# Moving part of the feed-forward operand preparation (the second block of h2 differences and two weight sums) from GpSimd to the vector engine

A Trainium2 kernel in raw Bass, reviewed for correctness before it was run.

## The reference

~~~python
import jax, jax.numpy as jnp
from jax import lax
import numpy as np
D_MODEL = 1024
BATCH = 1
SEQ = 1024
DEPTH = 1
DEC_BATCH = 8
DEC_SEQ = 1
PAST_LEN = 1024
PAGE_SIZE = 128
MIX_WIDTH = D_MODEL
HEAD_DIM = 64
CONV_A_WIDTH = MIX_WIDTH // 4
CONV_A_KERNEL = 31
H_DELTA = (3 * MIX_WIDTH) // (8 * HEAD_DIM)
H_FOX = (3 * MIX_WIDTH) // (8 * HEAD_DIM)
DELTA_WIDTH = H_DELTA * HEAD_DIM
FOX_WIDTH = H_FOX * HEAD_DIM
SHORT_CONV = 4
DELTA_CHUNK = 64
Q_BLOCK = 128
FORGET_BIAS_INIT = 2.0
D_FF = ((-(-8 * D_MODEL // 3) + 255) // 256) * 256
SPLITS = [
    CONV_A_WIDTH,
    2 * CONV_A_WIDTH,
    2 * CONV_A_WIDTH + 3 * DELTA_WIDTH,
    2 * CONV_A_WIDTH + 4 * DELTA_WIDTH,
    2 * CONV_A_WIDTH + 4 * DELTA_WIDTH + H_DELTA,
    2 * CONV_A_WIDTH + 4 * DELTA_WIDTH + 2 * H_DELTA,
    2 * CONV_A_WIDTH + 4 * DELTA_WIDTH + 2 * H_DELTA + 3 * FOX_WIDTH,
]
N_IN = SPLITS[-1] + H_FOX
kernel_name = 'hymba_conformer_gdn_fox_step'
def rmsnorm(x, g, eps=1e-6):
    xf = x.astype(jnp.float32)
    y = xf * lax.rsqrt(jnp.mean(xf * xf, axis=-1, keepdims=True) + eps)
    return (y * g.astype(jnp.float32)).astype(x.dtype)
def layernorm(x, g, b, eps=1e-5):
    xf = x.astype(jnp.float32)
    mu = jnp.mean(xf, axis=-1, keepdims=True)
    xc = xf - mu
    var = jnp.mean(xc * xc, axis=-1, keepdims=True)
    return (xc * lax.rsqrt(var + eps) * g.astype(jnp.float32) + b.astype(jnp.float32)).astype(x.dtype)
def l2norm(x, eps=1e-6):
    xf = x.astype(jnp.float32)
    return xf * lax.rsqrt(jnp.sum(xf * xf, axis=-1, keepdims=True) + eps)
def causal_dwconv(x, buf, w):
    width = w.shape[0]
    x_ext = jnp.concatenate([buf.astype(x.dtype), x], axis=1)
    y = lax.conv_general_dilated(
        x_ext, w.astype(x.dtype)[:, None, :], window_strides=(1,), padding='VALID',
        dimension_numbers=('NWC', 'WIO', 'NWC'), feature_group_count=x.shape[-1])
    return y, x_ext[:, x_ext.shape[1] - (width - 1):]
def gated_delta_rule(q, k, v, g, beta, s0):
    B, T, H, Dk = q.shape
    Dv = v.shape[-1]
    C = DELTA_CHUNK
    n = -(-T // C)
    pad = n * C - T
    def chunks(a):
        a = a.astype(jnp.float32)
        a = jnp.pad(a, [(0, 0), (0, pad)] + [(0, 0)] * (a.ndim - 2))
        a = a.reshape((B, n, C) + a.shape[2:])
        return jnp.moveaxis(a, (1, 3), (0, 2))
    qc = chunks(q) * (Dk ** -0.5)
    kc, vc, gc, bc = chunks(k), chunks(v), chunks(g), chunks(beta)
    gcum = jnp.cumsum(gc, axis=-1)
    idx = jnp.arange(C)
    causal = idx[:, None] >= idx[None, :]
    strict = idx[:, None] > idx[None, :]
    decay = jnp.exp(jnp.where(causal, gcum[..., :, None] - gcum[..., None, :], -jnp.inf))
    kb = kc * bc[..., None]
    lower = jnp.where(strict, jnp.einsum('nbhid,nbhjd->nbhij', kb, kc) * decay, 0.0)
    eye = jnp.eye(C, dtype=jnp.float32)
    tmat = lax.linalg.triangular_solve(lower + eye, jnp.broadcast_to(eye, lower.shape),
                                       left_side=True, lower=True, unit_diagonal=True)
    u = tmat @ (vc * bc[..., None])
    w = tmat @ (kb * jnp.exp(gcum)[..., None])
    qk = jnp.where(causal, jnp.einsum('nbhid,nbhjd->nbhij', qc, kc) * decay, 0.0)
    def step(S, xs):
        q_i, k_i, u_i, w_i, qk_i, g_i = xs
        v_new = u_i - jnp.einsum('bhck,bhkv->bhcv', w_i, S)
        o_i = (jnp.einsum('bhck,bhkv->bhcv', q_i * jnp.exp(g_i)[..., None], S)
               + jnp.einsum('bhij,bhjv->bhiv', qk_i, v_new))
        g_last = g_i[..., -1]
        S = (S * jnp.exp(g_last)[..., None, None]
             + jnp.einsum('bhck,bhcv->bhkv', k_i * jnp.exp(g_last[..., None] - g_i)[..., None], v_new))
        return S, o_i
    S, o = lax.scan(step, s0.astype(jnp.float32), (qc, kc, u, w, qk, gcum))
    o = jnp.moveaxis(o, (0, 2), (1, 3)).reshape(B, n * C, H, Dv)[:, :T]
    return o, S
def forgetting_attention(q, k_all, v_all, logf_all, past_len):
    B, T, H, D = q.shape
    S = k_all.shape[1]
    ck = jnp.moveaxis(jnp.cumsum(logf_all.astype(jnp.float32), axis=1), 2, 1)
    qb = Q_BLOCK if T % Q_BLOCK == 0 else T
    nb = T // qb
    q_blocks = jnp.moveaxis(q.reshape(B, nb, qb, H, D), 1, 0)
    cq_blocks = jnp.moveaxis(ck[:, :, past_len:].reshape(B, H, nb, qb), 2, 0)
    kpos = jnp.arange(S)
    scale = D ** -0.5
    def block(args):
        qi, cqi, bi = args
        s = jnp.einsum('bqhd,bkhd->bhqk', qi, k_all).astype(jnp.float32) * scale
        s = s + cqi[..., :, None] - ck[:, :, None, :]
        qpos = past_len + bi * qb + jnp.arange(qb)
        s = jnp.where(kpos[None, :] <= qpos[:, None], s, -jnp.inf)
        p = jax.nn.softmax(s, axis=-1)
        return jnp.einsum('bhqk,bkhd->bqhd', p.astype(v_all.dtype), v_all)
    out = lax.map(block, (q_blocks, cq_blocks, jnp.arange(nb)))
    return jnp.moveaxis(out, 0, 1).reshape(B, T, H, D)
def trunk_layer(x, p, l, buf_a, buf_b, s_delta, past_k, past_v, past_logf):
    B, T, _ = x.shape
    h = rmsnorm(x, p['g_pre_mix'][l])
    proj = h @ p['w_in'][l]
    a_val, a_gate, qkv_b, z_b, beta_raw, alpha_raw, qkv_c, f_raw = jnp.split(proj, SPLITS, axis=-1)
    u = a_val * jax.nn.sigmoid(a_gate)
    ca, new_buf_a = causal_dwconv(u, buf_a, p['conv_a_w'][l])
    y_a = jax.nn.silu(layernorm(ca + p['conv_a_b'][l], p['ln_a_g'][l], p['ln_a_b'][l]))
    cb, new_buf_b = causal_dwconv(qkv_b, buf_b, p['conv_b_w'][l])
    cb = jax.nn.silu(cb).reshape(B, T, 3, H_DELTA, HEAD_DIM)
    beta = jax.nn.sigmoid(beta_raw.astype(jnp.float32))
    g = -jnp.exp(p['a_log'][l].astype(jnp.float32)) * jax.nn.softplus(
        alpha_raw.astype(jnp.float32) + p['dt_bias'][l].astype(jnp.float32))
    o_d, new_s = gated_delta_rule(l2norm(cb[:, :, 0]), l2norm(cb[:, :, 1]), cb[:, :, 2], g, beta, s_delta)
    y_b = rmsnorm(o_d, p['norm_b_g'][l]) * jax.nn.silu(
        z_b.reshape(B, T, H_DELTA, HEAD_DIM).astype(jnp.float32))
    y_b = y_b.reshape(B, T, DELTA_WIDTH).astype(x.dtype)
    qkv = qkv_c.reshape(B, T, 3, H_FOX, HEAD_DIM)
    qf, kf, vf = qkv[:, :, 0], qkv[:, :, 1], qkv[:, :, 2]
    logf = jax.nn.log_sigmoid((f_raw + p['f_bias'][l]).astype(jnp.float32))
    k_all = jnp.concatenate([past_k.astype(kf.dtype), kf], axis=1)
    v_all = jnp.concatenate([past_v.astype(vf.dtype), vf], axis=1)
    logf_all = jnp.concatenate([past_logf.astype(jnp.float32), logf], axis=1)
    o_f = forgetting_attention(qf, k_all, v_all, logf_all, past_k.shape[1])
    y_c = o_f.reshape(B, T, FOX_WIDTH).astype(x.dtype)
    mix = jnp.concatenate([y_a, y_b, y_c], axis=-1) @ p['w_out'][l]
    x = x + rmsnorm(mix, p['g_post_mix'][l])
    h = rmsnorm(x, p['g_pre_ffn'][l])
    f = (jax.nn.silu(h @ p['w_gate'][l]) * (h @ p['w_up'][l])) @ p['w_down'][l]
    x = x + rmsnorm(f, p['g_post_ffn'][l])
    return x, (kf, vf, logf, new_buf_a, new_buf_b, new_s)
def setup_inputs(seed: int = 0) -> dict:
    key = jax.random.key(seed)
    ks = jax.random.split(key, 32)
    n_pages = PAST_LEN // PAGE_SIZE
    n_phys = (DEC_BATCH * n_pages * 5) // 4
    def nrm(k, shape, s):
        return jax.random.normal(k, shape, jnp.float32) * s
    x_prompt = nrm(ks[0], (BATCH, SEQ, D_MODEL), 1.0)
    x_sample = nrm(ks[1], (DEC_BATCH, DEC_SEQ, D_MODEL), 1.0)
    cache_k = nrm(ks[2], (DEPTH, n_phys, PAGE_SIZE, H_FOX, HEAD_DIM), 1.0)
    cache_v = nrm(ks[3], (DEPTH, n_phys, PAGE_SIZE, H_FOX, HEAD_DIM), 1.0)
    cache_logf = jax.nn.log_sigmoid(FORGET_BIAS_INIT + nrm(ks[4], (DEPTH, n_phys, PAGE_SIZE, H_FOX), 1.0))
    page_table = jax.random.permutation(ks[5], n_phys)[: DEC_BATCH * n_pages].reshape(
        DEC_BATCH, n_pages).astype(jnp.int32)
    state_conv_a = nrm(ks[6], (DEPTH, DEC_BATCH, CONV_A_KERNEL - 1, CONV_A_WIDTH), 0.5)
    state_conv_b = nrm(ks[7], (DEPTH, DEC_BATCH, SHORT_CONV - 1, 3 * DELTA_WIDTH), 1.0)
    state_delta = nrm(ks[8], (DEPTH, DEC_BATCH, H_DELTA, HEAD_DIM, HEAD_DIM), 0.1)
    w_in = nrm(ks[9], (DEPTH, D_MODEL, N_IN), D_MODEL ** -0.5)
    conv_a_w = nrm(ks[10], (DEPTH, CONV_A_KERNEL, CONV_A_WIDTH), CONV_A_KERNEL ** -0.5)
    conv_a_b = nrm(ks[11], (DEPTH, CONV_A_WIDTH), 0.02)
    ln_a_g = 1.0 + nrm(ks[12], (DEPTH, CONV_A_WIDTH), 0.05)
    ln_a_b = nrm(ks[13], (DEPTH, CONV_A_WIDTH), 0.02)
    conv_b_w = nrm(ks[14], (DEPTH, SHORT_CONV, 3 * DELTA_WIDTH), SHORT_CONV ** -0.5)
    a_log = jnp.log(jax.random.uniform(ks[15], (DEPTH, H_DELTA), jnp.float32, 1.0, 16.0))
    dt = jax.random.uniform(ks[16], (DEPTH, H_DELTA), jnp.float32, 0.001, 0.1)
    dt_bias = jnp.log(jnp.expm1(dt))
    norm_b_g = 1.0 + nrm(ks[17], (DEPTH, HEAD_DIM), 0.05)
    f_bias = FORGET_BIAS_INIT + nrm(ks[18], (DEPTH, H_FOX), 0.1)
    w_out = nrm(ks[19], (DEPTH, MIX_WIDTH, D_MODEL), MIX_WIDTH ** -0.5)
    g_pre_mix = 1.0 + nrm(ks[20], (DEPTH, D_MODEL), 0.05)
    g_post_mix = 1.0 + nrm(ks[21], (DEPTH, D_MODEL), 0.05)
    g_pre_ffn = 1.0 + nrm(ks[22], (DEPTH, D_MODEL), 0.05)
    g_post_ffn = 1.0 + nrm(ks[23], (DEPTH, D_MODEL), 0.05)
    w_gate = nrm(ks[24], (DEPTH, D_MODEL, D_FF), D_MODEL ** -0.5)
    w_up = nrm(ks[25], (DEPTH, D_MODEL, D_FF), D_MODEL ** -0.5)
    w_down = nrm(ks[26], (DEPTH, D_FF, D_MODEL), D_FF ** -0.5)
    return {
        'x_prompt': x_prompt, 'x_sample': x_sample,
        'cache_k': cache_k, 'cache_v': cache_v, 'cache_logf': cache_logf, 'page_table': page_table,
        'state_conv_a': state_conv_a, 'state_conv_b': state_conv_b, 'state_delta': state_delta,
        'w_in': w_in, 'conv_a_w': conv_a_w, 'conv_a_b': conv_a_b, 'ln_a_g': ln_a_g, 'ln_a_b': ln_a_b,
        'conv_b_w': conv_b_w, 'a_log': a_log, 'dt_bias': dt_bias, 'norm_b_g': norm_b_g, 'f_bias': f_bias,
        'w_out': w_out, 'g_pre_mix': g_pre_mix, 'g_post_mix': g_post_mix, 'g_pre_ffn': g_pre_ffn,
        'g_post_ffn': g_post_ffn, 'w_gate': w_gate, 'w_up': w_up, 'w_down': w_down,
    }
def reference(x_prompt, x_sample, cache_k, cache_v, cache_logf, page_table, state_conv_a, state_conv_b,
              state_delta, w_in, conv_a_w, conv_a_b, ln_a_g, ln_a_b, conv_b_w, a_log, dt_bias, norm_b_g,
              f_bias, w_out, g_pre_mix, g_post_mix, g_pre_ffn, g_post_ffn, w_gate, w_up, w_down):
    p = dict(w_in=w_in, conv_a_w=conv_a_w, conv_a_b=conv_a_b, ln_a_g=ln_a_g, ln_a_b=ln_a_b,
             conv_b_w=conv_b_w, a_log=a_log, dt_bias=dt_bias, norm_b_g=norm_b_g, f_bias=f_bias,
             w_out=w_out, g_pre_mix=g_pre_mix, g_post_mix=g_post_mix, g_pre_ffn=g_pre_ffn,
             g_post_ffn=g_post_ffn, w_gate=w_gate, w_up=w_up, w_down=w_down)
    B = x_prompt.shape[0]
    Bd = x_sample.shape[0]
    n_pages = page_table.shape[1]
    past_len = n_pages * PAGE_SIZE
    dt = x_prompt.dtype
    zero_buf_a = jnp.zeros((B, CONV_A_KERNEL - 1, CONV_A_WIDTH), dt)
    zero_buf_b = jnp.zeros((B, SHORT_CONV - 1, 3 * DELTA_WIDTH), dt)
    zero_s = jnp.zeros((B, H_DELTA, HEAD_DIM, HEAD_DIM), jnp.float32)
    empty_kv = jnp.zeros((B, 0, H_FOX, HEAD_DIM), dt)
    empty_logf = jnp.zeros((B, 0, H_FOX), jnp.float32)
    xp, xs = x_prompt, x_sample
    prompt_states, sample_states = [], []
    for l in range(DEPTH):
        xp, sp = trunk_layer(xp, p, l, zero_buf_a, zero_buf_b, zero_s, empty_kv, empty_kv, empty_logf)
        prompt_states.append(sp)
        past_k = cache_k[l][page_table].reshape(Bd, past_len, H_FOX, HEAD_DIM)
        past_v = cache_v[l][page_table].reshape(Bd, past_len, H_FOX, HEAD_DIM)
        past_logf = cache_logf[l][page_table].reshape(Bd, past_len, H_FOX)
        xs, ss = trunk_layer(xs, p, l, state_conv_a[l], state_conv_b[l], state_delta[l],
                             past_k, past_v, past_logf)
        sample_states.append(ss)
    k_p, v_p, logf_p, conv_a_p, conv_b_p, delta_p = [jnp.stack(t) for t in zip(*prompt_states)]
    k_s, v_s, logf_s, conv_a_s, conv_b_s, delta_s = [jnp.stack(t) for t in zip(*sample_states)]
    return (xp, xs, k_p, v_p, logf_p, conv_a_p, conv_b_p, delta_p,
            k_s, v_s, logf_s, conv_a_s, conv_b_s, delta_s)
_drawn_inputs = setup_inputs
def setup_inputs(seed=0):
    import zlib
    import numpy as np
    out = dict(_drawn_inputs(seed))
    spreads = {}
    factors = {'conv_a_b': 3.082, 'ln_a_b': 5.624}
    for name, (base, spread) in spreads.items():
        noise = np.random.default_rng([zlib.crc32(name.encode()), seed]).standard_normal(out[name].shape)
        drawn = base * np.exp(spread * noise) if base else spread * noise
        out[name] = __import__('jax').numpy.asarray(drawn.astype(out[name].dtype))
    for name, factor in factors.items():
        out[name] = (out[name] * factor).astype(out[name].dtype)
    return out
~~~

## The kernel before

This version passed the check below.

Parts that the change does not touch are left out, as marked.

~~~python
from contextlib import ExitStack
import concourse.bass as bass
import numpy as np
from concourse import mybir
F32 = mybir.dt.float32
F32R = mybir.dt.float32r
I32 = mybir.dt.int32
ALU = mybir.AluOpType
ACT = mybir.ActivationFunctionType
AX_X = mybir.AxisListType.X
P = 128
D = 1024
SEQ = 1024
NS = 8
T = SEQ + NS
KD = D // P
NG = 3
TG = T // NG
NT = 12
TT = T // NT
HD = 64
H = 6
PAIRS = H // 2
DW = H * HD
CA = 256
KA = 31
KB = 4
DFF = 2816
NF = DFF // P
NC = SEQ // P
PAGE = 128
NPAGE = 8
NPHYS = 80
COL_BETA = 2 * CA + 4 * DW
COL_QC = COL_BETA + 2 * H
COL_VC = COL_QC + 2 * DW
N_IN = COL_VC + DW + H
NV = DW + 3 * H
FIRST_TILES = COL_BETA // P
QC_TILES = 2 * DW // P
NPROJ = FIRST_TILES + QC_TILES
T_A, T_GATE, T_QB, T_KB, T_VB, T_Z, T_QC, T_KC = 0, 2, 4, 7, 10, 13, 16, 19
NEG = -1e30
SCALE = HD ** -0.5
RMS_EPS = 1e-6
LN_EPS = 1e-5
G_PRE_MIX, G_POST_MIX, G_PRE_FFN, G_POST_FFN, CONV_A_B, LN_G, LN_B, CONV_A_W = 0, 8, 16, 24, 32, 34, 36, 38
N_COLS_A = 38 + 2 * KA
CONV_B_W, NORM_B_G = 0, KB * 9
N_COLS_B = NORM_B_G + 1
BASE = 16512
O_CONST = BASE
O_VTOK = O_CONST + 16640
O_PROJ = O_VTOK + 9 * NV * 4 + 24
O_H = O_PROJ + NPROJ * T * 4
O_W = O_H + 2 * KD * T * 4
O_END = 229344
COLS = KD * T * 4
O_FOX = O_END - 3 * NS * NPAGE * H * 4 - 1024
KV_BYTES = NPAGE * DW * 4
O_TAIL_KV = O_FOX - KV_BYTES
# ... lines 62 to 72 left out
def semaphores(nc, ctx, *names):
    got = [nc.alloc_semaphore(n) for n in names]
# ... lines 75 to 113 left out
def fox_sample_tensors(nc, m):
# ... lines 115 to 128 left out
    m.logf_in = nc.alloc_semaphore("fs_logf_in")
# ... lines 130 to 145 left out
def output_weights(nc, m):
# ... lines 147 to 157 left out
    m.o_in = [nc.alloc_semaphore(f"mo_o_in{k}") for k in range(KD)]
    m.o_hi_cut, m.o_lo_cut = nc.alloc_semaphore("mo_o_hi_cut"), nc.alloc_semaphore("mo_o_lo_cut")
# ... lines 160 to 226 left out
class WeightRing:
    def __init__(self, nc, ctx, tag, off):
        at = nc.alloc_sbuf_tensor_at
        self.raw = [at(f"{tag}_raw{s}", [P, KD, P], F32, offset=off + s * 4096) for s in range(2)]
        self.lo = [at(f"{tag}_wlo{s}", [P, KD, P], F32R, offset=off + s * 4096) for s in range(2)]
        self.hi = [at(f"{tag}_whi{s}", [P, KD, P], F32R, offset=off + 8192 + s * 4096) for s in range(2)]
        self.end = off + 16384
def load_norm_rows(nc, m, h_hi, h_lo):
    with Phase(nc) as ctx:
# ... lines 236 to 239 left out
        off = O_PROJ
        raw = at("wv_raw", [P, KD, NV], F32, offset=off)
        w_hi = at("wv_hi", [P, KD, NV], F32R, offset=off + KD * NV * 4)
        w_lo = at("wv_lo", [P, KD, NV], F32R, offset=off + 2 * KD * NV * 4)
# ... lines 244 to 252 left out
        next_in = [nc.alloc_semaphore(f"in_w_in{s}") for s in range(2)]
        ps_t = [ctx.enter_context(nc.psum_tensor(f"ld_ps_t{s}", [P, KD, P], F32)) for s in range(2)]
        ps = ctx.enter_context(nc.psum_tensor("ps_rows", [P, 4, 512], F32))
# ... lines 256 to 260 left out
        x_in = semaphores(nc, ctx, *[f"x_in{n}" for n in range(4)])
        w_in = semaphores(nc, ctx, *[f"wv_in{k}" for k in range(KD)])
        w = m.w_in[0].rearrange("(k p) n -> p k n", p=P)
        with nc.Block() as block:
            @block.sync
            def _(sp):
# ... lines 267 to 273 left out
                sp.dma_start(m.ident[:], m.tables[0]).then_inc(ident_in, 16)
                sp.dma_start(raw[:, :, DW + H:NV], w[:, :, COL_BETA:COL_QC]).then_inc(gate_cols_in, 16)
                for k in range(KD):
                    sp.dma_start(raw[:, k, 0:DW + H], w[:, k, COL_VC:N_IN]).then_inc(w_in[k], 16)
                    if k in (3, 5, 7):
                        load((3, 5, 7).index(k) + 1)
                for c in range(4, tiles):
                    load(c)
                for s in range(2):
                    sp.dma_start(ring.raw[s][:], w[:, :, s * P:(s + 1) * P]).then_inc(next_in[s], 16)
                sp.wait_ge(const_in, 17 * 16)
            @block.gpsimd
# ... lines 286 to 314 left out
            def _(act):
# ... lines 316 to 334 left out
                def cut_high(k):
                    act.wait_ge(w_in[k], 16)
                    act.copy(w_hi[:, k], raw[:, k]).then_inc(w_hi_cut, 1)
                square(0)
                act.wait_ge(gate_cols_in, 16)
# ... lines 340 to 353 left out
                act.wait_ge(next_in[0], 16)
                act.copy(ring.hi[0][:], ring.raw[0][:]).then_inc(next_cut, 1)
                copy_rows(tiles - 2)
                copy_rows(tiles - 1)
            @block.vector
            def _(dve):
# ... lines 360 to 376 left out
                def cut_low(k):
                    dve.wait_ge(w_hi_cut, k + 1)
                    dve.tensor_tensor(w_lo[:, k], raw[:, k], w_hi[:, k].bitcast(F32), ALU.subtract).then_inc(w_lo_cut, 1)
                scale(0)
                for k in range(4):
# ... lines 382 to 392 left out
                dve.wait_ge(next_cut, 1)
                dve.tensor_tensor(ring.lo[0][:], ring.raw[0][:], ring.hi[0][:].bitcast(F32), ALU.subtract)
                dve.wait_ge(cols_turned, 1)
                dve.tensor_copy(m.cols_a[:], ps_t[1][:, 0, 0:N_COLS_A]).then_inc(cols_done, 1)
# ... lines 397 to 437 left out
def project_and_convolve(nc, m, h_hi, h_lo, begun):
    with Phase(nc) as ctx:
        at = nc.alloc_sbuf_tensor_at
        ring, w_in = begun
        ctx.own.extend(w_in)
        w = m.w_in[0].rearrange("(k p) n -> p k n", p=P)
        order = list(range(T_Z)) + [T_QC + j for j in range(PAIRS)] + [T_KC + j for j in range(PAIRS)] + [
            T_Z + j for j in range(PAIRS)]
        N = len(order)
        column = lambda s: order[s] * P if order[s] < FIRST_TILES else COL_QC + (order[s] - FIRST_TILES) * P
        CONV, QUERIES, KEYS, GATED = range(4, 13), range(13, 16), range(16, 19), range(19, N)
        CHUNKS = NC + 1
        R = NC + 1
# ... lines 451 to 502 left out
        main = [ctx.enter_context(nc.psum_tensor(f"pc_main{s}", [P, NG, 512], F32)) for s in range(2)]
        side = [ctx.enter_context(nc.psum_tensor(f"pc_side{s}", [P, 512], F32)) for s in range(2)]
# ... lines 505 to 554 left out
        ON_DVE = ("sums", "inv", "spread", "mean", "a_sums", "a_spread", "gates", "cums", "gram")
# ... lines 556 to 565 left out
        with nc.Block() as block:
# ... lines 567 to 780 left out
            def _(act):
                def cut(s):
                    act.wait_ge(w_in[s % 2], 16 * (s // 2 + 1))
                    if s >= 2:
                        act.wait_ge(multiplied, s - 1)
                    act.copy(ring.hi[s % 2][:], ring.raw[s % 2][:]).then_inc(w_hi, 1)
                def take(s):
                    act.wait_ge(multiplied, s + 1)
# ... lines 789 to 839 left out
                for s in range(1, N):
                    if s + 1 < N:
                        act.wait_ge(multiplied, s)
                        act.dma_start(ring.raw[(s + 1) % 2][:], w[:, :, column(s + 1):column(s + 1) + P]).then_inc(
                            w_in[(s + 1) % 2], 16)
                    if s - 1 < CONV[0] or s - 1 in QUERIES:
                        take(s - 1)
# ... lines 847 to 922 left out
            def _(dve):
# ... lines 924 to 928 left out
                def cut(s):
                    dve.wait_ge(w_hi, s)
                    dve.tensor_tensor(ring.lo[s % 2][:], ring.raw[s % 2][:], ring.hi[s % 2][:].bitcast(F32),
                                      ALU.subtract).then_inc(w_lo, 1)
                def widen(j):
# ... lines 934 to 1137 left out
def delta_rule(nc, m):
    with Phase(nc) as ctx:
        at = nc.alloc_sbuf_tensor_at
        W = 2 * PAIRS * HD
# ... lines 1142 to 1168 left out
        ps = ctx.enter_context(nc.psum_tensor("dl_ps", [P, 8, 512], F32))
# ... lines 1170 to 1173 left out
        LEVELS = 5
        PIECES = ((0, 3), (3, 6), (6, 8))
# ... lines 1176 to 1600 left out
def attend(nc, m):
    with Phase(nc) as ctx:
        at = nc.alloc_sbuf_tensor_at
        off = O_H + KD * T * 4
        N = NS * H
        QUAD = NS // 2
        PARTS = (range(0, 3), range(3, 6), range(6, NPAGE))
        PIECES = [(s, r) for s in range(2) for r in range(len(PARTS))]
        ROOM = QUAD * len(PARTS[0])
        HALF = NC // 2
# ... lines 1611 to 1621 left out
        U = len(units)
# ... lines 1623 to 1654 left out
        ps = ctx.enter_context(nc.psum_tensor("at_ps", [P, 8, 512], F32))
# ... lines 1656 to 1702 left out
        NO_BANK = ("square", "den_sum", "recip", "root", "inverse", "mix")
        on_act = lambda what: what[0] in ("v", "ab", "o", "rows") or what[0] == "values" and what[2] == 0
        HL = ("tot", "inv")
# ... lines 1706 to 2194 left out
def mix_and_feed(nc, m):
    with Phase(nc) as ctx:
# ... lines 2197 to 2205 left out
        TH = T // 2
        TQ = TH // 2
        KH = KD // 2
        BLOCK = KH * TH * 4
        STAT = KH * P * 4
# ... lines 2211 to 2219 left out
        y_lo = at("mo_y_lo", [P, KD, T], F32R, offset=O_H)
        h2 = at("h2", [P, KD, T], F32, offset=O_H)
        h2_lo = at("h2_lo", [P, KD, T], F32R, offset=O_H)
        o_hi, o_raw, o_lo, o_in, o_hi_cut, o_lo_cut = m.o_hi, m.o_raw, m.o_lo, m.o_in, m.o_hi_cut, m.o_lo_cut
        low, high = slice(0, KH), slice(KH, KD)
        first, second = slice(0, TH), slice(TH, T)
        own_hi = at("h2_own_hi", [P, KD, TH], F32R, offset=next_to)
# ... lines 2227 to 2230 left out
        t2 = at("h2_t2", [P, KH, TH], F32, offset=mid + 16384)
        moving = {1: (own_hi[:, low], own_lo[:, low]), 2: (own_hi[:, high], own_lo[:, high]),
                  3: (b22_hi, h2_lo[:, high, second]), 4: (t4_hi, h2_lo[:, high, first]),
                  5: (t1_hi, h2_lo[:, low, first]), 6: (t2_hi, t2_lo), 7: (t3_hi, h2_lo[:, low, second])}
        raw = [at(f"ff_raw{s}", [P, 2, KD, P], F32, offset=o) for s, o in enumerate((O_CONST + 512, near + 8 * STAT))]
        w_hi = [at(f"ff_w_hi{s}", [P, KH, P], F32R, offset=near + 2 * s * STAT) for s in range(4)]
        w_lo = [at(f"ff_w_lo{s}", [P, KH, P], F32R, offset=near + (2 * s + 1) * STAT) for s in range(4)]
# ... lines 2238 to 2280 left out
        ps = ctx.enter_context(nc.psum_tensor("mf_ps", [P, 8, 512], F32))
# ... lines 2282 to 2291 left out
        Q = len(tasks)
        BANKS = {1: 0, 2: 0, 6: 2, 7: 4, 4: 4, 5: 6, 3: 6}
        BANKS_OF_SECOND = {1: 6, 2: 6, 6: 4, 7: 2, 4: 2, 5: 6, 3: 6}
# ... lines 2295 to 2297 left out
        SUM_OF = {5: 0, 6: 1, 7: 2, 4: None, 3: 3, 1: None, 2: None}
        def stationary(u, n):
            if n == 1:
                return raw[u % 2][:, 0, low]
            if n == 2:
                return raw[u % 2][:, 0, high]
            if n == 4:
                return raw[u % 2][:, 1, high]
            if (u, n) == (1, 7):
                return early_sum[:]
            return sums[SUM_OF[n]][:]
        FIRST, SECOND, SEVENTH, SIXTH, FIFTH, THIRD = range(6)
        OPERAND = (0, 1, 5, 4, 3, 2, 6)
        WIDE = 6 * pairs
        STEPS = WIDE + 2 * pairs
# ... lines 2313 to 2316 left out
        LEAD = 3
# ... lines 2318 to 2327 left out
        LAST_TWO = (7, 8)
        known = [slice(0, 252), slice(252, 380)]
        tail = slice(380, TH)
        early = slice(0, 380)
        other = lambda j: slice(TH + j.start, TH + j.stop)
        (mix_g_in, ff_g_in, y_hi_cut, y_lo_cut, mixed, scaled, x1_done, h_done, turned, h2_done,
         own_hi_cut, own_lo_cut, t13_done, tail_done, t2_done, t4_done, moving_hi, moving_lo, b22_lo_cut) = semaphores(
            nc, ctx, *["mo_" + n for n in (
                "mix_g_in", "ff_g_in", "y_hi_cut", "y_lo_cut", "mixed", "scaled", "x1_done",
                "h_done", "turned", "h2_done", "own_hi_cut", "own_lo_cut", "t13_done", "tail_done", "t2_done", "t4_done",
                "moving_hi", "moving_lo", "b22_lo_cut")])
        x_in = semaphores(nc, ctx, *[f"mo_x_in{s}" for s in range(2)])
        x1_stored = semaphores(nc, ctx, *[f"mo_x1_stored{s}" for s in range(2)])
        early_summed = nc.alloc_semaphore("ff_early_summed")
        (sum_ready, w_hi_cut, w_lo_cut, multiplied, s1_done, u2_done, u3_done, c11_gated, c11_hidden, c22_done, c21_done,
         c12_done, gated, hidden, step_hi, step_lo, down_done, added, end_turned, end_scaled, sums_set, summed_pool,
         summed_dve, stored, t_summed, t_stored, s3_done, s2_done, s1_sum_done, s4_done, last_hi_cut, last_lo_cut, copied,
         u3_summed, c22_summed) = semaphores(
             nc, ctx, *["ff_" + n for n in (
                 "sum_ready", "w_hi_cut", "w_lo_cut", "multiplied", "s1_done", "u2_done", "u3_done", "c11_gated",
                 "c11_hidden", "c22_done", "c21_done", "c12_done", "gated", "hidden", "step_hi", "step_lo", "down_done",
                 "added", "end_turned", "end_scaled", "sums_set", "summed_pool", "summed_dve", "stored", "t_summed",
                 "t_stored", "s3_done", "s2_done", "s1_sum_done", "s4_done", "last_hi_cut", "last_lo_cut", "copied",
                 "u3_summed", "c22_summed")])
        w_in = semaphores(nc, ctx, "ff_w_in0", "ff_w_in1")
        hid_stored = semaphores(nc, ctx, "ff_hid_stored0", "ff_hid_stored1")
        step_in = semaphores(nc, ctx, *[f"ff_step_in{s}" for s in range(4)])
# ... lines 2355 to 2376 left out
        with nc.Block() as block:
            @block.sync
            def _(sp):
# ... lines 2380 to 2383 left out
                def load_w(u):
                    if u >= 2:
                        sp.wait_ge(w_lo_cut, place[u - 2, 3] + 1)
                    for f in range(2):
                        n = feature(u // 2, f)
                        sp.dma_start(raw[u % 2][:, f], weights[u % 2][:, :, n * P:(n + 1) * P]).then_inc(w_in[u % 2], 16)
                def store_hidden(i):
                    sp.wait_ge(c11_hidden, i + 1)
# ... lines 2392 to 2480 left out
            def _(pool):
                def low_differences(n):
                    j = known[n]
                    pool.tensor_tensor(h2[:, low, j], h2[:, low, other(j)], h2[:, low, j], ALU.subtract).then_inc(
                        t13_done, 1)
                    pool.wait_ge(t13_done, 2 * n + 1)
                    pool.tensor_tensor(h2[:, low, other(j)], h2[:, high, other(j)], h2[:, low, other(j)],
                                       ALU.subtract).then_inc(t13_done, 1)
                def weight_sums(u, half):
                    a = raw[u % 2]
                    if half == 0:
                        if u > 0:
                            pool.wait_ge(w_lo_cut, place[u - 1, 3] + 1)
                        pool.wait_ge(w_in[u % 2], 32 * (u // 2 + 1))
                        pool.tensor_tensor(sums[0][:], a[:, 1, low], a[:, 1, high], ALU.add).then_inc(sum_ready, 1)
                        pool.wait_ge(sum_ready, 4 * u + 1)
                        pool.tensor_tensor(sums[1][:], sums[0][:], a[:, 0, low], ALU.subtract).then_inc(sum_ready, 1)
                        if u == 1:
                            pool.wait_ge(sum_ready, 4 * u + 2)
                    elif u == 1:
                        pool.tensor_tensor(sums[3][:], a[:, 0, high], sums[1][:], ALU.subtract).then_inc(sum_ready, 2)
                    else:
                        pool.tensor_tensor(sums[2][:], a[:, 0, low], a[:, 1, low], ALU.subtract).then_inc(sum_ready, 1)
                        pool.wait_ge(sum_ready, 4 * u + 3)
                        pool.tensor_tensor(sums[3][:], a[:, 0, high], sums[1][:], ALU.subtract).then_inc(sum_ready, 1)
                def operand_sums(i):
                    b11, b12, b21, b22 = [hid[i % 2][:, f, a] for f in range(2) for a in range(2)]
                    t1, t2_sum, t3, t4 = [t_sum[:, n] for n in range(4)]
                    pool.wait_ge(hidden, 3 * (i + 1))
                    pool.wait_ge(c11_hidden, i + 1)
                    if i >= 1:
                        pool.wait_ge(t_stored, 64 * i)
                    pool.tensor_tensor(t1, b12, b11, ALU.subtract).then_inc(t_summed, 1)
                    pool.tensor_tensor(t3, b22, b12, ALU.subtract).then_inc(t_summed, 1)
                    pool.wait_ge(t_summed, 4 * i + 1)
                    pool.tensor_tensor(t2_sum, b22, t1, ALU.subtract).then_inc(t_summed, 1)
                    pool.wait_ge(t_summed, 4 * i + 3)
                    pool.tensor_tensor(t4, t2_sum, b21, ALU.subtract).then_inc(t_summed, 1)
                pool.wait_ge(h2_done, 7)
                pool.wait_ge(own_lo_cut, 5)
                low_differences(0)
                pool.wait_ge(mixed, tiles)
                weight_sums(0, 0)
                pool.wait_ge(h2_done, 8)
                low_differences(1)
                weight_sums(0, 1)
                pool.wait_ge(w_in[1], 32)
                pool.tensor_tensor(early_sum[:], raw[1][:, 0, low], raw[1][:, 1, low], ALU.subtract).then_inc(early_summed, 1)
                for u in range(NF):
                    if u + 1 < NF:
                        weight_sums(u + 1, 0)
                        weight_sums(u + 1, 1)
                    if u % 2 == 1:
                        i = u // 2
                        for n, (done, f, a) in enumerate(((c22_done, 1, 1), (c21_done, 1, 0), (c12_done, 0, 1))):
                            pool.wait_ge(done, u + 1)
                            pool.wait_ge(gated, 3 * i + n + 1)
                            part = hid[i % 2][:, f, a]
                            pool.tensor_tensor(part, part, rest[n][:], ALU.mult).then_inc(hidden, 1)
                        operand_sums(i)
                for t, c in enumerate(end_order):
                    if t not in LAST_TWO:
                        n = rows_of(c)
                        pool.wait_ge(x1_in[c], 16)
                        pool.wait_ge(end_scaled, t + 1)
                        pool.tensor_tensor(x1[c][0:n], x1[c][0:n], scaled_rows[t % 4][0:n], ALU.add).then_inc(summed_pool, 1)
            @block.scalar
            def _(act):
                def cut_y(p):
                    n = rows_at(p)
                    if p >= 2:
                        act.wait_ge(mixed, p - 1)
                    act.copy(y_hi[p % 2][:, :, 0:n], m.yT[:, :, tokens_at(p)]).then_inc(y_hi_cut, 1)
                def cut_own(p):
                    c = chunk_at[p]
                    cols = slice(c * P, min((c + 1) * P, TH))
                    act.wait_ge(h2_done, p + 1)
                    act.copy(own_hi[:, :, cols], h2[:, :, cols]).then_inc(own_hi_cut, 1)
                def cut_w(q):
                    u, n = tasks[q]
                    act.wait_ge(w_in[u % 2], 32 * (u // 2 + 1))
                    if (u, n) == (1, 7):
                        act.wait_ge(early_summed, 1)
                    elif SUM_OF[n] is not None:
                        act.wait_ge(sum_ready, 4 * u + SUM_OF[n] + 1)
                    if q >= 4:
                        act.wait_ge(multiplied, q - 3)
# ... lines 2568 to 2647 left out
                moving_part(t2_hi[:, :, early], t2[:, :, early])
                act.wait_ge(t13_done, 4)
                moving_part(t3_hi[:, :, early], h2[:, low, other(early)])
                act.wait_ge(t2_done, 2)
                moving_part(t2_hi[:, :, tail], t2[:, :, tail])
                cut_w(5)
                act.wait_ge(tail_done, 2)
                moving_part(t3_hi[:, :, tail], h2[:, low, other(tail)])
                gate_first(0)
                moving_part(t1_hi[:, :, early], h2[:, low, early])
                moving_part(t1_hi[:, :, tail], h2[:, low, tail])
                moving_part(b22_hi[:, :, early], h2[:, high, other(early)])
                cut_w(6)
                moving_part(b22_hi[:, :, tail], h2[:, high, other(tail)])
                cut_w(7)
                cut_w(8)
                act.wait_ge(t4_done, 1)
                moving_part(t4_hi[:, :, early], h2[:, high, early])
                act.wait_ge(t4_done, 2)
                moving_part(t4_hi[:, :, tail], h2[:, high, tail])
                for q in range(4, Q):
                    u, n = tasks[q]
# ... lines 2670 to 2697 left out
                    if j in stats_after:
                        take_root(stats_after[j])
                square(7)
                square(8)
                c0, count, seen = batches[4]
                act.wait_ge(end.squared, seen)
                act.activation(end.root[:, c0:c0 + count], end.sums[:, c0:c0 + count], ACT.Sqrt, bias=end_eps[:],
                               scale=1.0 / D).then_inc(end.rooted, 1)
            @block.vector
            def _(dve):
                def cut_y(p):
                    n = rows_at(p)
                    dve.wait_ge(y_hi_cut, p + 1)
                    dve.tensor_tensor(y_lo[:, :, tokens_at(p)], m.yT[:, :, tokens_at(p)], y_hi[p % 2][:, :, 0:n].bitcast(F32),
                                      ALU.subtract).then_inc(y_lo_cut, 1)
                def turn(p):
                    n = rows_at(p)
                    dve.wait_ge(turned, p + 1)
                    dve.tensor_tensor(h2[:, :, tokens_at(p)], columns(turn_banks(p))[:, :, 0:n],
                                      g2.unsqueeze(2).broadcast_to([P, KD, n]), ALU.mult).then_inc(h2_done, 1)
                def cut_own(p):
                    c = chunk_at[p]
                    cols = slice(c * P, min((c + 1) * P, TH))
                    dve.wait_ge(own_hi_cut, p)
                    dve.tensor_tensor(own_lo[:, :, cols], h2[:, :, cols], own_hi[:, :, cols].bitcast(F32),
                                      ALU.subtract).then_inc(own_lo_cut, 1)
                def cut_w(q):
                    dve.wait_ge(w_hi_cut, q + 1)
                    dve.tensor_tensor(w_lo[q % 4][:], stationary(*tasks[q]), w_hi[q % 4][:].bitcast(F32),
                                      ALU.subtract).then_inc(w_lo_cut, 1)
                def moving_part(count, to, src, hi):
                    dve.wait_ge(moving_hi, count)
                    dve.tensor_tensor(to, src, hi.bitcast(F32), ALU.subtract).then_inc(moving_lo, 1)
                def fourth(j):
                    dve.tensor_tensor(h2[:, high, j], h2[:, high, j], t2[:, :, j], ALU.subtract).then_inc(t4_done, 1)
                def cut_b22(count, cols, kept):
                    dve.wait_ge(moving_hi, count)
                    dve.tensor_tensor(h2_lo[:, high, cols], h2[:, high, cols], b22_hi[:, :, kept].bitcast(F32),
                                      ALU.subtract).then_inc(b22_lo_cut, 1)
                def second_sum(u):
                    dve.wait_ge(multiplied, place[u, 6] + 1)
                    dve.wait_ge(s1_done, u + 1)
                    if u > 0:
                        dve.wait_ge(c12_done, u)
                    dve.tensor_tensor(u2[:], s1[u % 2][:], in_ps(u, 6), ALU.add).then_inc(u2_done, 1)
                def third_sum(u):
                    dve.wait_ge(multiplied, place[u, 7] + 1)
                    dve.wait_ge(u2_done, u + 1)
                    if u > 0:
                        dve.wait_ge(c22_done, u)
                    dve.tensor_tensor(u3[:], u2[:], in_ps(u, 7), ALU.add).then_inc(u3_done, 1)
                def hide_first(u):
                    i = u // 2
                    dve.wait_ge(multiplied, place[u, 2] + 1)
                    dve.wait_ge(c11_gated, i + 1)
                    part = hid[i % 2][:, 0, 0]
                    dve.tensor_tensor(part, part, in_ps(u, 2), ALU.mult).then_inc(c11_hidden, 1)
                def last_sum(u, n):
                    i = u // 2
                    dve.wait_ge(multiplied, place[u, n] + 1)
                    k = (5, 4, 3).index(n)
                    f, a = ((1, 1), (1, 0), (0, 1))[k]
                    if n == 5:
                        dve.wait_ge(u3_done, u + 1)
                    if u % 2 == 0:
                        if i >= 2:
                            dve.wait_ge(hid_stored[i % 2], 48 * (i // 2))
                            dve.wait_ge(t_summed, 4 * (i - 1))
                        to = hid[i % 2][:, f, a]
                    else:
                        if i > 0:
# ... lines 2769 to 2857 left out
                def stats(batch):
                    c0, count, seen = batches[batch]
                    end.take_mean(dve, c0, P, count, seen)
                    end.invert(dve, batch, c0, P, count)
                    dve.wait_ge(end.inverted, batch + 1)
                    for t in range(seen - count, seen):
                        scale(t)
                dve.memset(end.sums[:], 1.0).then_inc(sums_set, 1)
                dve.memset(end_eps[:], RMS_EPS).then_inc(sums_set, 1)
                cut_y(0)
                for n, k in enumerate(m.o_first[1:], 1):
                    dve.wait_ge(o_hi_cut, n + 1)
                    dve.tensor_tensor(o_lo[k][:], o_raw[k][:], o_hi[:, k].bitcast(F32), ALU.subtract).then_inc(o_lo_cut, 1)
                cut_y(1)
                dve.wait_ge(mix_g_in, 16)
                for p in range(tiles):
                    n = rows_at(p)
                    post.take_mean(dve, p, n)
                    post.invert(dve, p, p, n)
                    dve.wait_ge(post.inverted, p + 1)
                    dve.scalar_tensor_tensor(out=buf[p % 2][0:n], in0=wide(rows_banks(p), n), scalar=post.factor(p, n),
                                             in1=mix_g[0:n], op0=ALU.mult, op1=ALU.mult).then_inc(scaled, 1)
                    dve.wait_ge(scaled, p + 1)
                    dve.wait_ge(x_in[p % 2], 16 * (p // 2 + 1))
                    dve.tensor_tensor(x[p % 2][0:n], x[p % 2][0:n], buf[p % 2][0:n], ALU.add).then_inc(x1_done, 1)
                    if p >= 1:
                        turn(p - 1)
                    if p + 2 < tiles:
                        cut_y(p + 2)
                    pre.take_mean(dve, p, n)
                    pre.invert(dve, p, p, n)
                    if 2 <= p <= 6:
                        cut_own(p - 1)
                    if p in (4, 5, 6, 7):
                        cut_w(p - 4)
                dve.wait_ge(t13_done, 3)
                dve.wait_ge(mixed, tiles)
                dve.tensor_tensor(t2[:, :, early], h2[:, high, other(early)], h2[:, low, early], ALU.subtract).then_inc(
                    t2_done, 1)
                cut_w(4)
                turn(tiles - 1)
                moving_part(1, t2_lo[:, :, early], t2[:, :, early], t2_hi[:, :, early])
                dve.wait_ge(h2_done, tiles)
                dve.tensor_tensor(h2[:, low, tail], h2[:, low, other(tail)], h2[:, low, tail], ALU.subtract).then_inc(
                    tail_done, 1)
                dve.wait_ge(tail_done, 1)
                dve.tensor_tensor(t2[:, :, tail], h2[:, high, other(tail)], h2[:, low, tail], ALU.subtract).then_inc(
                    t2_done, 1)
                dve.tensor_tensor(h2[:, low, other(tail)], h2[:, high, other(tail)], h2[:, low, other(tail)],
                                  ALU.subtract).then_inc(tail_done, 1)
                moving_part(3, t2_lo[:, :, tail], t2[:, :, tail], t2_hi[:, :, tail])
                moving_part(2, h2_lo[:, low, other(early)], h2[:, low, other(early)], t3_hi[:, :, early])
                cut_w(5)
                moving_part(4, h2_lo[:, low, other(tail)], h2[:, low, other(tail)], t3_hi[:, :, tail])
                hide_first(1)
                moving_part(5, h2_lo[:, low, early], h2[:, low, early], t1_hi[:, :, early])
                moving_part(6, h2_lo[:, low, tail], h2[:, low, tail], t1_hi[:, :, tail])
                cut_w(6)
                second_sum(0)
                cut_w(7)
                cut_w(8)
                dve.wait_ge(t2_done, 2)
                fourth(early)
                fourth(tail)
                cut_b22(8, other(tail), tail)
                moving_part(9, h2_lo[:, high, early], h2[:, high, early], t4_hi[:, :, early])
                third_sum(0)
                moving_part(10, h2_lo[:, high, tail], h2[:, high, tail], t4_hi[:, :, tail])
                for q in range(5, Q):
                    u, n = tasks[q]
                    if 9 <= q + 3 < Q:
                        cut_w(q + 3)
                    if n == 6:
                        second_sum(u)
                        if u == 1:
                            third_sum(u)
                    elif n == 2 and u % 2 == 1:
                        hide_first(u)
                    elif n == 7:
                        if u > 1:
                            third_sum(u)
                    elif n in (5, 4, 3):
                        last_sum(u, n)
                        if u == 0 and n == 5:
                            cut_b22(7, other(early), early)
                    if u == NF - 1 and n in (5, 4):
                        cut_step((5, 4).index(n))
                cut_step(2)
                for j in range(STEPS):
                    if j + 4 < WIDE:
                        sum_blocks(j + 4)
                    if j < WIDE and j % pairs == pairs - 2 and j // pairs != FIFTH:
                        for n in range(KH):
                            product_out(j + 1, n)
                    for ahead in range(cut_through(j - 1), cut_through(j)):
                        cut_step(ahead)
                    if j % pairs == pairs - 1 and (j >= WIDE or j // pairs == FIFTH):
                        for n in range(KH):
                            product_out(j, n)
                    if FIFTH * pairs + 2 <= j < FIFTH * pairs + 2 + KH:
# ... lines 2958 to 2976 left out
            def _(pe):
# ... lines 2978 to 2993 left out
                def turn(p):
                    n = rows_at(p)
                    pe.wait_ge(h_done, p + 1)
                    if p == tiles - 1:
                        pe.wait_ge(h2_done, p)
                    elif p >= 2:
                        pe.wait_ge(h2_done, p - 1)
                    for k in range(KD):
                        last = pe.transpose(columns(turn_banks(p))[:, k, 0:n], buf[p % 2][0:n, k * P:(k + 1) * P],
                                            m.ident[0:n, 0:n])
                    last.then_inc(turned, 1)
                def wait_banks(u, n):
                    if n == 1:
# ... lines 3007 to 3009 left out
                        elif u == 1:
                            pe.wait_ge(h2_done, tiles - 2)
                        elif u == 2 or u % 2 == 1:
                            pe.wait_ge(c11_gated, (u + 1) // 2)
# ... lines 3014 to 3024 left out
                    elif n == 7:
                        if u == 0:
                            pe.wait_ge(h2_done, tiles)
                        elif u <= 2:
                            pe.wait_ge(u2_done, u)
# ... lines 3030 to 3151 left out
def program(nc, m):
    at = nc.alloc_sbuf_tensor_at
    m.x1_dram = nc.dram_tensor("x1_rows", [T, D], F32).ap()
    m.c_dram = nc.dram_tensor("c_rows", [H * NC, P], F32).ap()
    m.ops_dram = nc.dram_tensor("hidden_operands", [7, NF // 2, P, T // 2], F32).ap()
    m.c_stored = nc.alloc_semaphore("c_stored")
    m.rows_dram = nc.dram_tensor("delta_rows", [2, 2, NC, 2 * PAIRS * HD], F32).ap()
    m.rows_stored = nc.alloc_semaphore("delta_rows_stored")
    m.rows_in = [nc.alloc_semaphore(f"delta_rows_in{s}") for s in range(2)]
    m.final_state_stored = nc.alloc_semaphore("final_state_stored")
    m.first_bias = [at(f"first_bias{e}", [P, SEQ], F32, offset=O_TAIL_KV + e * SEQ * 4) for e in range(2)]
    m.first_bias_in = nc.alloc_semaphore("first_bias_in")
# ... lines 3164 to 3203 left out
def build(nc, ins, outs):
    m = Mem()
    (m.x_prompt, m.x_sample, m.cache_k, m.cache_v, m.cache_logf, m.page_table, m.state_conv_a, m.state_conv_b,
     m.state_delta, m.w_in, m.conv_a_w, m.conv_a_b, m.ln_a_g, m.ln_a_b, m.conv_b_w, m.a_log, m.dt_bias, m.norm_b_g,
     m.f_bias, m.w_out, m.g_pre_mix, m.g_post_mix, m.g_pre_ffn, m.g_post_ffn, m.w_gate, m.w_up, m.w_down,
     m.tables, m.head_table) = ins
# ... lines 3210 to 3212 left out
_INS = ["x_prompt", "x_sample", "cache_k", "cache_v", "cache_logf", "page_table", "state_conv_a", "state_conv_b",
        "state_delta", "w_in", "conv_a_w", "conv_a_b", "ln_a_g", "ln_a_b", "conv_b_w", "a_log", "dt_bias", "norm_b_g",
        "f_bias", "w_out", "g_pre_mix", "g_post_mix", "g_pre_ffn", "g_post_ffn", "w_gate", "w_up", "w_down"]
_OUTS = [(1, SEQ, D), (NS, 1, D), (1, 1, SEQ, H, HD), (1, 1, SEQ, H, HD), (1, 1, SEQ, H), (1, 1, KA - 1, CA),
         (1, 1, KB - 1, 3 * DW), (1, 1, H, HD, HD), (1, NS, 1, H, HD), (1, NS, 1, H, HD), (1, NS, 1, H),
         (1, NS, KA - 1, CA), (1, NS, KB - 1, 3 * DW), (1, NS, H, HD, HD)]
def kernel(**inputs):
# ... lines 3220 to 3225 left out
    for name in _INS + ["tables", "head_table"]:
# ... lines 3227 to 3233 left out
        ins.append(nc.dram_tensor(f"in_{name}_dram", a.shape, _mybir.dt.from_np(a.dtype), kind="ExternalInput").ap())
    outs = [nc.dram_tensor(f"out_{i}_dram", shape, _mybir.dt.float32, kind="ExternalOutput").ap()
# ... lines 3236 to 3240 left out
~~~

## The change

The change relieves GpSimd at the start of the feed-forward stage. The differences over `known[1]`, and the first unit's weight sums `sums[2]` and `sums[3]`, are now computed on the vector engine, just before they are needed. GpSimd keeps `low_differences(0)`, `weight_sums(0, 0)` and `early_sum`, so it reaches `early_sum` sooner. The existing semaphores `t13_done` and `sum_ready` keep their totals, so the scalar engine's consumers stay as they were.

~~~diff
--- before.py
+++ after.py
@@ -2521,10 +2521,8 @@
                 low_differences(0)
                 pool.wait_ge(mixed, tiles)
                 weight_sums(0, 0)
                 pool.wait_ge(h2_done, 8)
-                low_differences(1)
-                weight_sums(0, 1)
                 pool.wait_ge(w_in[1], 32)
                 pool.tensor_tensor(early_sum[:], raw[1][:, 0, low], raw[1][:, 1, low], ALU.subtract).then_inc(early_summed, 1)
                 for u in range(NF):
                     if u + 1 < NF:
@@ -2729,8 +2727,14 @@
                     dve.wait_ge(moving_hi, count)
                     dve.tensor_tensor(to, src, hi.bitcast(F32), ALU.subtract).then_inc(moving_lo, 1)
                 def fourth(j):
                     dve.tensor_tensor(h2[:, high, j], h2[:, high, j], t2[:, :, j], ALU.subtract).then_inc(t4_done, 1)
+                def first_difference(j):
+                    dve.tensor_tensor(h2[:, low, j], h2[:, low, other(j)], h2[:, low, j], ALU.subtract).then_inc(
+                        t13_done, 1)
+                def second_difference(j):
+                    dve.tensor_tensor(h2[:, low, other(j)], h2[:, high, other(j)], h2[:, low, other(j)],
+                                      ALU.subtract).then_inc(t13_done, 1)
                 def cut_b22(count, cols, kept):
                     dve.wait_ge(moving_hi, count)
                     dve.tensor_tensor(h2_lo[:, high, cols], h2[:, high, cols], b22_hi[:, :, kept].bitcast(F32),
                                       ALU.subtract).then_inc(b22_lo_cut, 1)
@@ -2889,15 +2893,21 @@
                     if 2 <= p <= 6:
                         cut_own(p - 1)
                     if p in (4, 5, 6, 7):
                         cut_w(p - 4)
+                dve.wait_ge(h2_done, 8)
+                first_difference(known[1])
                 dve.wait_ge(t13_done, 3)
                 dve.wait_ge(mixed, tiles)
                 dve.tensor_tensor(t2[:, :, early], h2[:, high, other(early)], h2[:, low, early], ALU.subtract).then_inc(
                     t2_done, 1)
+                dve.wait_ge(t13_done, 3)
+                second_difference(known[1])
                 cut_w(4)
                 turn(tiles - 1)
                 moving_part(1, t2_lo[:, :, early], t2[:, :, early], t2_hi[:, :, early])
+                dve.wait_ge(w_in[0], 32)
+                dve.tensor_tensor(sums[2][:], raw[0][:, 0, low], raw[0][:, 1, low], ALU.subtract).then_inc(sum_ready, 1)
                 dve.wait_ge(h2_done, tiles)
                 dve.tensor_tensor(h2[:, low, tail], h2[:, low, other(tail)], h2[:, low, tail], ALU.subtract).then_inc(
                     tail_done, 1)
                 dve.wait_ge(tail_done, 1)
@@ -2918,8 +2928,10 @@
                 cut_w(8)
                 dve.wait_ge(t2_done, 2)
                 fourth(early)
                 fourth(tail)
+                dve.wait_ge(sum_ready, 3)
+                dve.tensor_tensor(sums[3][:], raw[0][:, 0, high], sums[1][:], ALU.subtract).then_inc(sum_ready, 1)
                 cut_b22(8, other(tail), tail)
                 moving_part(9, h2_lo[:, high, early], h2[:, high, early], t4_hi[:, :, early])
                 third_sum(0)
                 moving_part(10, h2_lo[:, high, tail], h2[:, high, tail], t4_hi[:, :, tail])
~~~

## The check

The check is the build for the chip, then a run in the instruction-level simulator with its race detector on. The run must end, and the outputs must be finite and agree with the reference within bounds. The ways it can end:

A. it passes
B. a data race: two accesses to the same memory (SBUF, PSUM or DRAM) that nothing orders, a PSUM bank conflict among them
C. a semaphore race: a wait that different increments can meet, or an increment or clear that is not ordered with a wait and can change what the wait sees
D. deadlock or hang: instructions wait on each other for ever, whether the build finds the cycle, the simulator stops, or the run times out
E. NaN or inf turns up in an output or on the way
F. wrong values: finite, but they differ from the reference by more than the check allows
G. a read of memory that was never written or still holds another tile's data, or an access out of bounds
H. the build refuses the kernel: no space, an operand or instruction that the hardware rules do not allow, or a check of the builder such as low-precision accumulation
I. the chip stops the program with an error

## The review, before the run

**`t13_done` (least trusted).** Before the change only GpSimd incremented it, four times in program order, so each value named one instruction. Now GpSimd gives two increments and the vector engine gives two.

- `low_differences(0)` still runs its first subtract with `.then_inc(t13_done, 1)`, then `pool.wait_ge(t13_done, 2 * n + 1)`. With n = 0 this is a wait for 1, and it is meant to prove that GpSimd's own first subtract has finished.
- The vector engine runs `dve.wait_ge(h2_done, 8)` and then `first_difference(known[1])`, which also adds 1 to `t13_done`.

Nothing visible orders that vector increment after GpSimd's first subtract. GpSimd starts on `h2_done` 7 and `own_lo_cut` 5, both produced by the vector engine. The vector engine then goes on through the end of its tile loop without waiting on anything GpSimd produced. In that stretch `turn(7)` and `cut_w(3)` depend on PE and ACT. Tasks 0 to 3 appear to be products 1 and 2, which need no weight sum. The vector engine first waits for GpSimd at `dve.wait_ge(t13_done, 3)`, after its own increment.

So the value 1 can come from either engine. If the vector increment lands first, GpSimd's second subtract overwrites `h2[:, low, other(j)]` while the first may still be reading it. The Trainium skill's GPSIMD Engine Reference says consecutive Pool instructions are no barrier between the cores. In likely timing GpSimd's subtract of 4 × 252 elements per partition finishes first and the values come out right. The ordering is still unproven, which is what a race detector reports. Waiting for GpSimd's two increments before `first_difference`, or using a separate semaphore, would close it.

**Other waits on `t13_done`.** The vector wait for 3 precedes `second_difference`, so only GpSimd's two and the first vector increment can make 3. ACT's wait for 4 needs all four. Both are sound.

**`sum_ready`.** This one is also split: GpSimd gives 1 and 2, the vector engine gives 3 and 4. The `sums[2]` increment follows `cut_w(4)`, which waits `w_hi_cut` 5. The `t2` operand is prepared first, so task 4 should be (0, 6), whose ACT cut waits `sum_ready` 2. GpSimd's wait for 1 is therefore past before the vector engine adds anything. `sums[3]` follows `dve.wait_ge(sum_ready, 3)`. GpSimd's next increments sit behind `w_lo_cut` at `place[0, 3] + 1`, which needs value 4. This split is ordered.

**Deadlock.** `sums[2]` precedes the vector `cut_w(5)`, so ACT can cut (0, 7). `sums[3]` comes after `cut_w(8)`, so (0, 3) must be task 9 or later. The task list is not shown. Order 6, 7, 5, 4, 3, with (1, 7) placed early by `early_sum`, puts (0, 3) at 9. ACT's wait for `t13_done` 4 needs `second_difference`, which precedes `moving_part(1, ...)` on the vector engine, so there is no cycle.

**Memory in h2.** `known[0]` touches columns 0–251 and 516–767. `known[1]` touches 252–379 and 768–895. These are disjoint between the engines. All five `cut_own` reads come earlier on the vector engine, with ACT's reads proven by `own_hi_cut`. `h2_done` reaches 8 with `turn(7)`, before the new wait. The early `t2` subtract still sees both first differences through value 3.

**Weights.** `raw[0]` is covered by `dve.wait_ge(w_in[0], 32)`. Its reload waits for `w_lo_cut` of (0, 3), after both vector sums. `sums[1]` is rewritten only behind the same wait. `early_sum` keeps its waits on `w_in[1]` and `h2_done` 8.

**Numerics and rules.** Formulas, dtypes and shapes are the same as before. Both SBUF inputs start at partition 0. No new PSUM access is added.

Chances: A 12%, B 6%, C 73%, D 6%, E 0.5%, F 1%, G 0.5%, H 0.5%, I 0.5%.

Forecast: C

## The result

The version failed with a semaphore race.

~~~text
SemaphoreRace: DVE (I-14217) increments semaphore 144:mo_t13_done from 2 to 3 and is not ordered after Pool (I-12227)'s wait for it >= 1, which can be met by Pool (I-12225) (incremented it to 1) and also by this update: on hardware the wait may pass after either.
~~~

## The repair

A later version passed the same check. Against the failing version:

~~~diff
--- before.py
+++ after.py
@@ -2889,29 +2889,31 @@
                     if p + 2 < tiles:
                         cut_y(p + 2)
                     pre.take_mean(dve, p, n)
                     pre.invert(dve, p, p, n)
                     if 2 <= p <= 6:
                         cut_own(p - 1)
                     if p in (4, 5, 6, 7):
                         cut_w(p - 4)
                 dve.wait_ge(h2_done, 8)
+                dve.wait_ge(t13_done, 2)
                 first_difference(known[1])
                 dve.wait_ge(t13_done, 3)
                 dve.wait_ge(mixed, tiles)
                 dve.tensor_tensor(t2[:, :, early], h2[:, high, other(early)], h2[:, low, early], ALU.subtract).then_inc(
                     t2_done, 1)
                 dve.wait_ge(t13_done, 3)
                 second_difference(known[1])
                 cut_w(4)
                 turn(tiles - 1)
                 moving_part(1, t2_lo[:, :, early], t2[:, :, early], t2_hi[:, :, early])
                 dve.wait_ge(w_in[0], 32)
+                dve.wait_ge(sum_ready, 2)
                 dve.tensor_tensor(sums[2][:], raw[0][:, 0, low], raw[0][:, 1, low], ALU.subtract).then_inc(sum_ready, 1)
                 dve.wait_ge(h2_done, tiles)
                 dve.tensor_tensor(h2[:, low, tail], h2[:, low, other(tail)], h2[:, low, tail], ALU.subtract).then_inc(
                     tail_done, 1)
                 dve.wait_ge(tail_done, 1)
                 dve.tensor_tensor(t2[:, :, tail], h2[:, high, other(tail)], h2[:, low, tail], ALU.subtract).then_inc(
                     t2_done, 1)
                 dve.tensor_tensor(h2[:, low, other(tail)], h2[:, high, other(tail)], h2[:, low, other(tail)],
                                   ALU.subtract).then_inc(tail_done, 1)
~~~

## Which parts matter

Each of these was run through the same check:

- only the part of the repair at lines 2898 to 2898 (from `first_difference(known[1])`) of the failing version: passed the check
- only the part of the repair at lines 2909 to 2909 (from `dve.tensor_tensor(sums[2][:], raw[0][:, 0, low], raw[0][:, 1, low], AL`) of the failing version: failed with a semaphore race, as before

## Why

The fault is that `t13_done` got a second engine counting on it while one wait still took its value as GpSimd's own.

GpSimd's `low_differences(0)` adds 1, then runs `pool.wait_ge(t13_done, 2 * n + 1)`, which with n = 0 is a wait for 1. It then runs its second subtract and adds 1 again. The wait means "GpSimd's first subtract is complete". Before the change that held, because only GpSimd added to `t13_done`: values 1 to 4 were its four subtracts in order.

The change moved the `known[1]` pair to the vector engine. There `first_difference(known[1])` also adds 1 to `t13_done`, behind only `dve.wait_ge(h2_done, 8)`. The vector engine itself increments `h2_done`, in `turn`. So that wait says nothing about how far GpSimd has got. The vector engine's first wait on the pair, `dve.wait_ge(t13_done, 3)`, comes after its own increment. Value 1 could therefore come from GpSimd's first subtract or from the vector engine's.

The tool reports just this. In the run the vector increment took the count "from 2 to 3", so both GpSimd increments had already landed. What it rejects is that the increment "is not ordered after Pool (I-12227)'s wait for it >= 1". By the counts, the increment to 1 is GpSimd's first subtract, and the wait is the one with n = 0.

The repair line that matters is `dve.wait_ge(t13_done, 2)` before `first_difference(known[1])`. At that point the vector engine has added nothing, so 2 can only be GpSimd's two increments. The second of them is issued only after GpSimd's wait for 1 has passed. The vector increment is thus ordered after that wait. This is a cure, not a silencing: the ordering now exists in the program. Run alone, this line passed the check.

The other line, `dve.wait_ge(sum_ready, 2)` before `sums[2]`, has nothing to do with the failure. Alone, it failed with a semaphore race, as before, and the version without it passed. The `sum_ready` handover therefore needed no new wait for this check. The likely reason is that `cut_w(4)` stands earlier on the vector engine and waits on a scalar-engine cut that itself waits for `sum_ready` 2. That rests on task 4 being (0, 6), and the task list is left out.

The second `dve.wait_ge(t13_done, 3)`, before `second_difference(known[1])`, repeats a wait already passed and adds no order. Removing it was not run.

A separate semaphore for the vector engine's pair would also split the two meanings. Not run.

The evidence does not settle whether the vector increment could ever really arrive before GpSimd's first subtract ends. In the reported run it did not.

## On a chip

Harm is possible in principle but not shown: the values go wrong only if the vector increment arrives first and GpSimd's second subtract then overwrites `h2[:, low, other(j)]` while the first still reads it. Both subtracts cover the same partitions, and the Trainium skill's GPSIMD Engine Reference says each core starts the next instruction after finishing its own share of the previous one, warning about partitions a different core wrote, so this pair may well come out right on a chip. No chip run is shown.

## The review in hindsight

The review was right. The deciding step was to list who increments `t13_done` after the change, set that against the wait inside `low_differences(0)`, and conclude "So the value 1 can come from either engine." It also noticed that the only gate, `h2_done` 8, is raised by the vector engine itself, and that the wait for 3 comes too late. It judged that GpSimd would probably finish first in time, and the tool's "from 2 to 3" agrees.

Its treatment of `sum_ready` held as well: it called that split ordered, and the version without a wait there passed.

One flaw is real. To show damage it cited the statement that consecutive Pool instructions are no barrier between the cores. That warning is about reading partitions a different core wrote. Here both subtracts use the same partitions, so each core meets only its own share, and the citation supports the harm less than the review suggests. The forecast does not depend on it.

## What to carry to other kernels

When work moves to another engine and keeps its semaphore, list every wait on that semaphore, low values included, and ask which increments can now meet each one. A correct total does not help a wait in the middle of the count. Check that the new engine's first increment cannot meet a wait meant for the old engine's increments, for instance because it is ordered after that wait; in the run above, a wait for the two increments GpSimd owed by then, the second issued after its wait for 1, was enough to pass the check. A handover already ordered by another chain may need no added wait: the `sum_ready` split passed this check without one.
